# A change to a kernel

A Trainium2 kernel in Tile for eight cores. Each change is traced through the code before it is run; then its result is given, and at the end why.

## The inputs

From the reference program:

~~~python
D_MODEL = 2048
BATCH = 1
SEQ = 512
DEPTH = 2
CHUNK = 64
EPS = 1e-6
NUM_BUCKETS = 32
MAX_DISTANCE = 1024
N_ATTN_HEADS = 16
A_HEADS = N_ATTN_HEADS
A_KV_HEADS = 4
A_HEAD_DIM = D_MODEL // 32
A_WIDTH = A_HEADS * A_HEAD_DIM
A_KV_WIDTH = A_KV_HEADS * A_HEAD_DIM
A_WINDOW = 128
B_HEADS = 4
B_QK_DIM = D_MODEL // 16
B_V_DIM = D_MODEL // 8
B_QK_WIDTH = B_HEADS * B_QK_DIM
B_V_WIDTH = B_HEADS * B_V_DIM
B_CONV = 4
C_HEADS = N_ATTN_HEADS
C_HEAD_DIM = D_MODEL // 16
C_WIDTH = C_HEADS * C_HEAD_DIM
C_LATENT = D_MODEL // 4
C_IDX_HEADS = 8
C_IDX_DIM = D_MODEL // 32
C_TOPK_MAX = 256
C_QUERY_BLOCK = 128
EVEN_WIDTHS = (A_WIDTH, A_KV_WIDTH, A_KV_WIDTH, A_WIDTH,
               B_QK_WIDTH, B_QK_WIDTH, B_V_WIDTH, B_HEADS, B_HEADS, B_V_WIDTH, B_V_WIDTH)
EVEN_IN = sum(EVEN_WIDTHS)
EVEN_OUT = A_WIDTH + B_V_WIDTH
ODD_WIDTHS = (C_WIDTH, C_LATENT, C_IDX_HEADS * C_IDX_DIM, C_IDX_DIM, C_IDX_HEADS, C_WIDTH)
ODD_IN = sum(ODD_WIDTHS)
def setup_float32(seed: int = 0) -> dict:
    key = jax.random.key(0)
    ks = jax.random.split(key, 24)
    ne = (DEPTH + 1) // 2
    no = DEPTH // 2
    f32 = jnp.float32
    def nrm(k, shape, scale):
        return jax.random.normal(k, shape, f32) * scale
    def gain(k, shape):
        return 1.0 + 0.02 * jax.random.normal(k, shape, f32)
    return {
        'x': nrm(ks[0], (BATCH, SEQ, D_MODEL), 1.0),
        'rel_bias': nrm(ks[1], (NUM_BUCKETS, N_ATTN_HEADS), 0.3),
        'norm_even': gain(ks[2], (ne, D_MODEL)),
        'w_in_even': nrm(ks[3], (ne, D_MODEL, EVEN_IN), D_MODEL ** -0.5),
        'a_q_norm': gain(ks[4], (ne, A_HEAD_DIM)),
        'a_k_norm': gain(ks[5], (ne, A_HEAD_DIM)),
        'a_sinks': nrm(ks[6], (ne, A_HEADS), 0.5),
        'b_conv_w': nrm(ks[7], (ne, B_CONV, 2 * B_QK_WIDTH), B_CONV ** -0.5),
        'b_conv_b': nrm(ks[8], (ne, 2 * B_QK_WIDTH), 0.02),
        'b_i_bias': nrm(ks[9], (ne, B_HEADS), 0.1),
        'b_f_bias': jnp.linspace(3.0, 6.0, B_HEADS, dtype=f32)[None, :] + nrm(ks[10], (ne, B_HEADS), 0.1),
        'b_out_norm': gain(ks[11], (ne, B_V_WIDTH)),
        'w_out_even': nrm(ks[12], (ne, EVEN_OUT, D_MODEL), EVEN_OUT ** -0.5),
        'norm_odd': gain(ks[13], (no, D_MODEL)),
        'w_in_odd': nrm(ks[14], (no, D_MODEL, ODD_IN), D_MODEL ** -0.5),
        'c_kv_norm': gain(ks[15], (no, C_LATENT)),
        'c_w_uk': nrm(ks[16], (no, C_LATENT, C_HEAD_DIM), C_LATENT ** -0.5),
        'c_w_uv': nrm(ks[17], (no, C_HEADS, C_LATENT, C_HEAD_DIM), C_LATENT ** -0.5),
        'c_q_norm': gain(ks[18], (no, C_HEAD_DIM)),
        'c_k_norm': gain(ks[19], (no, C_HEAD_DIM)),
        'w_out_odd': nrm(ks[20], (no, C_WIDTH, D_MODEL), C_WIDTH ** -0.5),
    }
def setup_float32(seed=0):
    import zlib
    import numpy as np
    out = dict(_drawn_inputs(seed))
    spreads = {}
    factors = {'norm_even': 4.534,
     'a_q_norm': 8.0,
     'a_k_norm': 8.0,
     'a_sinks': 8.0,
     'b_conv_b': 8.0,
     'b_i_bias': 200.0,
     'b_out_norm': 7.924,
     'norm_odd': 4.739,
     'c_kv_norm': 8.0,
     'c_q_norm': 8.0,
     'c_k_norm': 8.0}
    for name, (base, spread) in spreads.items():
        noise = np.random.default_rng([zlib.crc32(name.encode()), seed]).standard_normal(out[name].shape)
        drawn = base * np.exp(spread * noise) if base else spread * noise
        out[name] = __import__('jax').numpy.asarray(drawn.astype(out[name].dtype))
    for name, factor in factors.items():
        out[name] = (out[name] * factor).astype(out[name].dtype)
    return out
def setup_inputs():
    return {k: jnp.asarray(v).astype(jnp.bfloat16) for k, v in setup_float32(0).items()}
~~~

## The kernel

This version passes the check below. Parts that the changes do not touch are left out, as marked.

~~~python
import math
# ... lines 2 to 7 stand in the diff
ALU = mybir.AluOpType
ACT = mybir.ActivationFunctionType
AX = mybir.AxisListType
G8 = [list(range(8))]
EPS = 1e-6
NEG = -1e30
def input_shard_spec():
# ... lines 15 to 34 stand in the diff
    (3, 3, "cqt0 cqt1 cqt2 cqt3 cvg cva qn1 k1 kn1 gz0 gz1 gz2 gz3 cvL cvs"),
    (3, 4, "mska qT kT1 v1 gzT0 gzT1 idh"),
# ... lines 37 to 48 left out
def _consts():
    i = np.arange(128)
    ident = np.eye(128, dtype=np.float32)
    anti = ident[::-1]
    anti64 = np.zeros((128, 128), np.float32)
# ... lines 54 to 66 left out
    cb = np.concatenate([ident, anti, anti64, head_sel, sel, onehot], 1)
# ... lines 68 to 74 left out
    cf = np.concatenate([ident, upper, mask, dup, np.ones((128, 128)), -np.ones((128, 128))], 1).astype(np.float32)
# ... lines 76 to 80 left out
def kernel(tc, ins, outs):
    nc = tc.nc
    out = outs[0]
    pid = nc.partition_id()
    hp = pid // 2
    par = pid % 2
    cb_np, cf_np, vm_np = _consts()
    cb_d = nc.inline_tensor(cb_np, name="consts_b")
    cf_d = nc.inline_tensor(cf_np, name="consts_f")
    vm_d = nc.inline_tensor(vm_np, name="valid_mask")
    from contextlib import ExitStack
    with ExitStack() as st:
        sb = st.enter_context(tc.sbuf_pool(name="sb", bufs=1))
        wk = st.enter_context(tc.sbuf_pool(name="wk", bufs=2))
# ... lines 95 to 99 left out
        def ar(shape, dt, name):
            size = int(np.prod(shape[1:])) * (4 if dt == F32 else 2)
            size = -(-size // 32) * 32
            a, b = life[name]
            busy = sorted((o, o + n) for o, n, c, d in placed if c <= b and a <= d)
            at = 0
            for lo, hi in busy:
                if lo - at >= size:
                    break
                at = max(at, hi)
            placed.append((at, size, a, b))
            return arena.tile(shape, dt, name=name, offset=at, tag=name)
        def ps(shape, dt=F32, name="ps"):
            return pp.tile(shape, dt, name=name, tag="ps")
        def pg(shape, dt=F32, name="pg"):
            return pp.tile(shape, dt, name=name, tag="pg", bufs=2)
        w_e = ins["w_in_even"].rearrange("b (k p) n -> p (b k) n", p=128)
        xv = ins["x"].rearrange("b (t p) d -> p (b t) d", p=128)
# ... lines 118 to 149 stand in the diff
        nc.gpsimd.dma_start(out=rows2[12:13, 0:64], in_=ins["a_k_norm"][:, :])
        nc.gpsimd.dma_start(out=rows2[12:13, 64:128], in_=ins["a_k_norm"][:, :])
# ... lines 152 to 157 left out
        nc.gpsimd.dma_start(out=gb[:, 1:2], in_=ins["b_f_bias"][:, bass.ds(hp, 1)].partition_broadcast(128).rearrange("p a b -> p (a b)"))
        snk = sb.tile([2, 1], BF, name="snk")
# ... lines 160 to 175 stand in the diff
        nc.sync.dma_start(out=woe[:], in_=ins["w_out_even"].rearrange("b (k p) n -> p (b k) n", p=128))
        w_o = ins["w_in_odd"].rearrange("b (k p) n -> p (b k) n", p=128)
        w_o2 = ins["w_in_odd"].rearrange("b k n -> (b k) n")
        wx = ar([128, 2, 584], BF, "wx")
# ... lines 180 to 186 stand in the diff
        def allgather(mine, every):
# ... lines 188 to 193 stand in the diff
            nc.vector.tensor_scalar(v[:, 0:w], ss, s2 / n, EPS * s2, ALU.mult, ALU.add)
            nc.gpsimd.tensor_tensor(dst, v[:, 0:w], mh[:, 0:w], ALU.pow)
        def bcast_cols(cols, name):
            b = ps([128, 512], name="bc")
            for j in range(4):
                nc.tensor.matmul(b[:, 128 * j:128 * j + 128], cols[:, j:j + 1].to_broadcast([128, 128]), idf, start=True, stop=True)
            o = ar([128, 512], F32, name)
            nc.scalar.copy(o[:], b[:])
            return o
        gt = pg([128, 16], BF)
        nc.tensor.transpose(gt[:], rows[0:16, :], idb[0:16, 0:16])
# ... lines 205 to 213 stand in the diff
            for t in range(4):
                nc.tensor.transpose(tp[:, 128 * t:128 * t + 128], xs[g][:, t, 128 * i:128 * i + 128], idb)
            nc.scalar.activation(hT[k][:, 0, :], tp[:], ACT.Copy, scale=ge[:, k:k + 1])
            nc.vector.scalar_tensor_tensor(hT[k][:, 1, :], tp[:], ge[:, k:k + 1], hT[k][:, 0, :], ALU.mult, ALU.subtract)
# ... lines 218 to 224 stand in the diff
            if k < 15:
                transposes(k + 1)
# ... lines 227 to 234 stand in the diff
        wkv = ar([128, 16, 128], BF, "wkv")
        wukv = ar([128, 4, 384], BF, "wukv")
        def late_loads():
            nc.sync.dma_start(out=wkv[:], in_=w_o[:, :, bass.ds(hp * 128 + 2048, 128)])
            nc.sync.dma_start(out=wq[:], in_=w_o[:, :, bass.ds(pid * 256, 256)])
            nc.sync.dma_start(out=wukv[:, :, 0:128], in_=ins["c_w_uk"].rearrange("b (k p) n -> p (b k) n", p=128))
            uv = ins["c_w_uv"].rearrange("b h c d -> (b h c) d")
            for h in range(2):
                nc.sync.dma_start(
                    out=wukv[:, :, 128 + 128 * h:256 + 128 * h],
                    in_=uv[bass.ds(pid * 1024 + 512 * h, 512), :].rearrange("(k p) n -> p k n", p=128),
# ... lines 246 to 278 stand in the diff
                    for _ in fl:
                        pass
                    return
                left[0] -= 1
                next(fl, None)
        cols = {}
        def small_columns():
            ct = ps([128, 32], BF)
            nc.tensor.transpose(ct[:], rows2[:], idb[0:32, 0:32])
            col = sb.tile([128, 32], F32, name="col")
# ... lines 289 to 297 left out
        hank = ar([128, 2, 512], BF, "hank")
        hank2 = sb.tile([128, 128], BF, name="hank2")
        def t5_bias():
            vec = sb.tile([2, 640], BF, name="vec")
            vp = ps([2, 512])
            nc.tensor.matmul(vp[:], rb[:], onehot[0:32, 0:512], start=True, stop=True)
            vp2 = ps([2, 128])
            nc.tensor.matmul(vp2[:], rb[:], onehot[0:32, 512:640], start=True, stop=True)
            nc.scalar.copy(vec[:, 0:512], vp[:])
            nc.scalar.copy(vec[:, 512:640], vp2[:])
            vd_ = dr.tile([2, 640], BF, name="vecd")
            nc.sync.dma_start(out=vd_[:, :], in_=vec[:])
            va = vd_[:, :]
            for h in range(2):
                nc.sync.dma_start(out=hank2[64 * h:64 * h + 64, :], in_=bass.AP(va.tensor, va.offset + 640 * h + 384, [[1, 64], [1, 128]]))
            for h in range(2):
                nc.sync.dma_start(out=hank[:, h, :], in_=bass.AP(va.tensor, va.offset + 640 * h, [[1, 128], [1, 512]]))
        hbh = ar([128, 512], FH, "hbh")
# ... lines 316 to 323 stand in the diff
            col = cols["col"]
# ... lines 325 to 327 left out
            tokb = ar([128, 4, 136], F32, "tokb")
# ... lines 329 to 341 left out
            yield
            b = ps([128, 512], name="bc")
# ... lines 344 to 365 stand in the diff
            nc.vector.scalar_tensor_tensor(lf, gf[:], 0.0, fln[:], ALU.min, ALU.subtract)
            yield
            Bp = ps([128, 4])
            nc.tensor.matmul(Bp[:], upper, lf, start=True, stop=False)
            for j in range(1, 4):
                nc.tensor.matmul(Bp[:], ones, lfp[:, 3 - j:7 - j], start=False, stop=(j == 3))
            Bc = sb.tile([128, 4], F32, name="Bc")
# ... lines 373 to 379 stand in the diff
                nc.tensor.matmul(arow[:, 128 * j:128 * j + 128], ac[:, j:j + 1], idf, start=True, stop=True)
            zrow = ar([1, 512], F32, "zrow")
# ... lines 382 to 390 stand in the diff
            Mc = ps([128, 4])
            for j in range(4):
                nc.tensor.matmul(Mc[:, j:j + 1], mrow[:, 128 * j:128 * j + 128], ones[0:1, 0:1], start=True, stop=True)
            dg = ar([128, 4, 128], F32, "dg")
# ... lines 395 to 400 left out
            for j in reversed(range(4)):
                if j < 3:
# ... lines 403 to 409 stand in the diff
                nc.tensor.matmul(sp[:, n0:512], k2[:, n0:n0 + 128], q2[:, n0:512], start=True, stop=True)
# ... lines 411 to 454 left out
            nc.vector.tensor_tensor(hbl[:], y[:], hbh[:], ALU.subtract)
# ... lines 456 to 462 stand in the diff
            rsqrt_mean(r3[:], s3[:], 64.0, 12)
            r3v = r3[:].rearrange("p (t h) -> p t h", t=4)
            vv = ar([128, 4, 2, 64], F32, "vv")
# ... lines 466 to 468 left out
            nc.gpsimd.memset(qbd[:], 0.0)
# ... lines 470 to 481 stand in the diff
            for t in range(4):
# ... lines 483 to 485 left out
            for h in range(2):
                hs = slice(64 * h, 64 * h + 64)
# ... lines 488 to 530 left out
            for b in range(2):
# ... lines 532 to 536 left out
                for h in range(2):
                    hs = slice(64 * h, 64 * h + 64)
                    nc.vector.scalar_tensor_tensor(ya[hs, 4 * b:4 * b + 4, :], av[hs, :, h, :], 0.5, oav[hs, 4 * b:4 * b + 4, :], ALU.mult, ALU.mult)
# ... lines 540 to 603 stand in the diff
        nc.gpsimd.memset(a2a[:, :, 2, :], 0.0)
        ga = ar([128, 260], F32, "ga")
# ... lines 606 to 608 left out
        gaa = ar([128, 8, 260], F32, "gaa")
        a2ra = ar([128, 8, 192], F32, "a2ra")
        a2rb = ar([128, 8, 128], F32, "a2rb")
# ... lines 612 to 616 left out
        with tc.collective(replica_groups=G8, shared_outs=[s1a[0][:], s1a[1][:], gaa[:], a2ra[:], a2rb[:]], sems=5) as cc:
            incs = []
            for b in range(2):
                incs.append(cc.remote_dma_broadcast_einops(s1a[b][:], s1h[b][:], remote_sem=cc.sems[b], repeat="R p f -> S p R f"))
# ... lines 621 to 626 left out
            idx_mm(ikp[:], lik, (0,))
# ... lines 628 to 647 stand in the diff
            nc.vector.tensor_copy(a2b[:, :, 0, :], view(iqp[2]))
            idx_mm(iqp[3][:], liq[3], (0, 1))
            nc.scalar.copy(a2b[:, :, 1, :], view(iqp[3]))
            incs.append(cc.remote_dma_broadcast_einops(a2rb[:], a2b[:].rearrange("p s b t -> p s (b t)"), remote_sem=cc.sems[4], rearrange="R p S f -> S p R f"))
            for i, every in enumerate((s1a[0], s1a[1], gaa, a2ra, a2rb)):
                cc.wait_inc(cc.sems[i], incs[i], acquire=[every[:]])
# ... lines 654 to 657 left out
        r1 = sb.tile([128, 4], F32, name="r1")
        korder = [(r, b) for b in range(2) for r in range(8)]
        cv1 = ar([128, 256], F32, "cvL")
# ... lines 661 to 671 left out
        x1m = ar([128, 4, 256], F32, "x1m")
# ... lines 673 to 679 stand in the diff
            nc.vector.tensor_tensor(cv1[:], p[:], R1[:, bass.ds(par * 256, 256)], ALU.mult)
# ... lines 681 to 686 left out
            with tc.collective(replica_groups=G8, shared_outs=[cva[:], ssca[:]], sems=2) as cc:
                a = cc.remote_dma_broadcast_einops(cva[:], cvg[:], remote_sem=cc.sems[0], repeat="R p f -> S p R f")
                b = cc.remote_dma_broadcast_einops(ssca[:], ssc[:], remote_sem=cc.sems[1], repeat="R p f -> S p R f")
                cc.wait_inc(cc.sems[0], a, acquire=[cva[:]])
                cc.wait_inc(cc.sems[1], b, acquire=[ssca[:]])
        sq8 = sb.tile([128, 8], F32, name="sq8")
        def cq(ts):
            for t in ts:
                p = pg([128, 256], name="cp")
                for n, (r, b) in enumerate(korder):
                    nc.tensor.matmul(p[:], s1a[b][:, r, 128 * t:128 * t + 128], wq[:, 2 * r + b, :], start=(n == 0), stop=(n == 15))
                    yield
                nc.scalar.activation(cqt[t][:].rearrange("p h d -> p (h d)"), p[:], ACT.Copy, scale=r1[:, t:t + 1])
                for h in range(2):
                    junk = wk.tile([128, 128], F32, name="junkf")
                    nc.scalar.activation(junk[:], cqt[t][:, h, :], ACT.Square, accum_out=sq8[:, 2 * t + h:2 * t + h + 1])
# ... lines 703 to 745 left out
        def cz():
            for t in range(4):
# ... lines 748 to 753 left out
                th = wk.tile([128, 256], F32, name="thz")
# ... lines 755 to 769 left out
        def run(g, n=10 ** 6):
            for _ in range(n):
                try:
# ... lines 773 to 833 stand in the diff
            src = sp0
            for it in range(16):
# ... lines 836 to 839 left out
                src = work
# ... lines 841 to 853 left out
            nc.vector.tensor_scalar(msk[:], sp0[:], t1[:, 1:2], NEG, ALU.is_lt, ALU.mult)
# ... lines 855 to 872 stand in the diff
            n = 128 * (j + 1)
            l = ps([128, 512], name="l1")
            for c0 in range(0, n, 256):
                c1 = min(c0 + 256, n)
                nc.tensor.matmul(l[:, c0:c1], anti, hank[:, h, 512 - n + c0:512 - n + c1], start=(c0 == 0), stop=False, skip_group_check=True)
# ... lines 878 to 883 stand in the diff
        for r_ in tk:
            if r_ is not None:
                mska = r_
        og, oga, pbs, dgs = {}, {}, {}, {}
        def stage1(j):
# ... lines 889 to 908 left out
        def stage2(j):
# ... lines 910 to 923 left out
            for h in range(2):
                for i in range(j + 1):
# ... lines 926 to 933 stand in the diff
            for r in range(8):
                for h in range(2):
# ... lines 936 to 953 stand in the diff
~~~

## The check

Each version is built for the chip and then run in the instruction-level simulator with its race detector on. The run must end, and the outputs must be finite and agree with the reference within bounds. A version can fail by a data race, a semaphore race, a deadlock, NaN or inf, wrong values, a read of memory that it has not written, or a refusal by the build. The simulator fills memory that was never written with NaN and refuses most reads of bytes that still belong to an earlier tile. Tile gives a tile its slot at its first write; tiles of one tag take their slots in the order in which the code first writes them, while other ready work may be reordered; a deadlock over slots is found when the kernel is built. The race detector takes semaphore waits and drains, with what follows from them, as order. Queue order serves between TensorE's matmuls and transposes, except in the row-tile case below; on another engine it does not order a compute instruction's write after an earlier compute instruction's read, whatever the distance. It also counts as data races, when nothing orders them, two engines on one PSUM bank and 32-partition quadrant, reads included; two matmuls from different row tiles of one tiling mode into one bank and quadrant; and two Pool instructions in which different Q7 cores both read or both write the same 16 partitions, the cores being counted from each operand's start partition. A wait on an engine's compute instruction covers its earlier compute instructions. Most reads of SBUF or PSUM bytes last written under another tensor's name are refused, padding included.

## Change 1, to the kernel above

~~~diff
--- before.py
+++ after.py
@@ -2,6 +2,7 @@
 import numpy as np
 import concourse.bass as bass
 from concourse import mybir
+from concourse.replica_groups import get_cc_xor_peer_info
 BF = mybir.dt.bfloat16
 FH = mybir.dt.float16
 F32 = mybir.dt.float32
@@ -15,20 +16,20 @@
     ax = ("core_a", "core_b", "hbm")
     return {"w_out_even": (None, None, ax), "w_out_odd": (None, None, ax)}
 _LIFE = [
-    (0, 9, "cb cf vmask hank"),
-    (0, 0, "xs0 xs1 xs2 xs3 xs4 xs5 wb0 wb1 wb2 wb3 wb4 wb5 wf0 wf1 wf2 wf3 wf4 wf5"),
+    (0, 9, "cb cbi cf vmask hank"),
+    (0, 0, "xs0 xs1 xs2 xs3 wb0 wb1 wb2 wb3 wf0 wf1 wf2 wf3"),
     (0, 1.9, "hT0 hT1 hT2 hT3 hT4 hT5 hT6 hT7 hT8 hT9 hT10 hT11 hT12 hT13 hT14 hT15 wa wg2 wg3 wg4"),
     (0, 2, "woe xo"),
     (0, 3, "wx"),
     (1, 3, "wq wkv wukv"),
     (2, 3, "wz"),
     (3, 9, "woo"),
-    (1, 1.9, "R0 tokb toka oz oo oa"),
-    (1, 1.2, "xp0 xp1 cv0 cv1 zrow mrow dg"),
-    (1, 1.5, "qk0 qk1 E0 E1 E2 E3"),
+    (1, 1.9, "R0 tokb toka kvb oz oo oa"),
+    (1, 1.2, "xp0 cv0 zrow mrow dg"),
+    (1, 1.5, "qk E0 E1 E2 E3"),
     (1.3, 1.9, "nums nsq SC yb sq3 qn kn vv vs qbd kT ea pt0 pt1 ya"),
     (1, 2, "hbh hbl hah hal hbah hbal"),
-    (2, 2, "haah haal"),
+    (1.6, 2, "haah haal"),
     (2, 9, "x1T x1m"),
     (2, 3, "s1h0 s1h1 s1l0 s1l1 sqx"),
     (3, 3, "a2a a2b a2ra a2rb ga gaa s1a0 s1a1 R1 iks ikT iqa iqb0 iqb1 iwt selw sp0 work top bt msk"),
@@ -118,32 +119,33 @@
         mh = sb.tile([128, 12], F32, name="mh")
         nc.gpsimd.memset(mh[:], -0.5)
         rows = sb.tile([32, 128], BF, name="rows")
-        cb = ar([128, 1664], BF, "cb")
-        groups = [(0, 1), (1, 2), (2, 4), (4, 8), (8, 12), (12, 16)]
+        cbi = ar([128, 128], BF, "cbi")
+        nc.scalar.dma_start(out=cbi[:], in_=cb_d[:, 0:128])
+        nc.scalar.dma_start(out=rows[0:16, :], in_=ins["norm_even"].rearrange("b (k p) -> (b k) p", p=128))
+        groups = [(0, 2), (2, 6), (6, 11), (11, 16)]
         xs, wb, wf, where = [], [], [], {}
         for g, (k0, k1) in enumerate(groups):
             n = k1 - k0
             ks = slice(k0, k1)
             xs.append(ar([128, 4, 128 * n], BF, f"xs{g}"))
             wb.append(ar([128, n, 136], BF, f"wb{g}"))
-            wf.append(ar([128, n, 2, 128], BF, f"wf{g}"))
+            wf.append(ar([128, n, 128], BF, f"wf{g}"))
+            q = nc.sync if g else nc.scalar
             nc.sync.dma_start(out=xs[g][:], in_=xv[:, :, 128 * k0:128 * k1])
-            if g == 0:
-                nc.scalar.dma_start(out=cb[:], in_=cb_d[:, :])
-                nc.sync.dma_start(out=rows[0:16, :], in_=ins["norm_even"].rearrange("b (k p) -> (b k) p", p=128))
-            nc.scalar.dma_start(out=wf[g][:, :, 0, :], in_=w_e[:, ks, bass.ds(hp * 128 + 2560, 128)])
-            nc.sync.dma_start(out=wf[g][:, :, 1, :], in_=w_e[:, ks, bass.ds(hp * 128 + 3072, 128)])
-            nc.scalar.dma_start(out=wb[g][:, :, 0:128], in_=w_e[:, ks, bass.ds(pid * 128 + 3584, 128)])
-            nc.sync.dma_start(out=wb[g][:, :, 128:136], in_=w_e[:, ks, 4608:4616])
+            nc.sync.dma_start(out=wf[g][:], in_=w_e[:, ks, bass.ds(hp * 128 + par * 512 + 2560, 128)])
+            q.dma_start(out=wb[g][:, :, 0:128], in_=w_e[:, ks, bass.ds(pid * 128 + 3584, 128)])
+            q.dma_start(out=wb[g][:, :, 128:136], in_=w_e[:, ks, 4608:4616])
             for k in range(k0, k1):
                 where[k] = (g, k - k0)
+        cb = ar([128, 1664], BF, "cb")
+        nc.sync.dma_start(out=cb[:], in_=cb_d[:, :])
+        cf = ar([128, 768], F32, "cf")
+        nc.sync.dma_start(out=cf[:], in_=cf_d[:, :])
         rows2 = sb.tile([32, 128], BF, name="rows2")
         cw = ins["b_conv_w"].rearrange("b j n -> (b j) n")
         nc.gpsimd.memset(rows2[:], 0.0)
-        nc.gpsimd.dma_start(out=rows2[0:4, :], in_=cw[:, bass.ds(hp * 128, 128)])
-        nc.gpsimd.dma_start(out=rows2[4:8, :], in_=cw[:, bass.ds(hp * 128 + 512, 128)])
-        nc.gpsimd.dma_start(out=rows2[8:9, :], in_=ins["b_conv_b"][:, bass.ds(hp * 128, 128)])
-        nc.gpsimd.dma_start(out=rows2[9:10, :], in_=ins["b_conv_b"][:, bass.ds(hp * 128 + 512, 128)])
+        nc.gpsimd.dma_start(out=rows2[0:4, :], in_=cw[:, bass.ds(hp * 128 + par * 512, 128)])
+        nc.gpsimd.dma_start(out=rows2[8:9, :], in_=ins["b_conv_b"][:, bass.ds(hp * 128 + par * 512, 128)])
         nc.gpsimd.dma_start(out=rows2[10:11, :], in_=ins["b_out_norm"][:, bass.ds(pid * 128, 128)])
         nc.gpsimd.dma_start(out=rows2[11:12, 0:64], in_=ins["a_q_norm"][:, :])
         nc.gpsimd.dma_start(out=rows2[11:12, 64:128], in_=ins["a_q_norm"][:, :])
@@ -160,16 +162,15 @@
         nc.gpsimd.dma_start(out=snk[:], in_=ins["a_sinks"][:, bass.ds(pid * 2, 2)].rearrange("b (h o) -> (b h) o", o=1))
         rb = sb.tile([32, 2], BF, name="rb")
         nc.gpsimd.dma_start(out=rb[:], in_=ins["rel_bias"][:, bass.ds(pid * 2, 2)])
-        wa = ar([128, 16, 256], BF, "wa")
-        nc.sync.dma_start(out=wa[:, :, 0:128], in_=w_e[:, :, bass.ds(pid * 128, 128)])
-        nc.sync.dma_start(out=wa[:, :, 128:192], in_=w_e[:, :, bass.ds(hp * 64 + 1024, 64)])
-        nc.sync.dma_start(out=wa[:, :, 192:256], in_=w_e[:, :, bass.ds(hp * 64 + 1280, 64)])
-        cf = ar([128, 768], F32, "cf")
-        nc.sync.dma_start(out=cf[:], in_=cf_d[:, :])
         wg = {}
-        for f, c0 in ((4, 5640), (3, 4616), (2, 1536)):
+        for f, c0 in ((4, 5640), (3, 4616)):
             wg[f] = ar([128, 16, 128], BF, f"wg{f}")
             nc.sync.dma_start(out=wg[f][:], in_=w_e[:, :, bass.ds(pid * 128 + c0, 128)])
+        wa = ar([128, 16, 192], BF, "wa")
+        nc.sync.dma_start(out=wa[:, :, 0:128], in_=w_e[:, :, bass.ds(pid * 128, 128)])
+        nc.sync.dma_start(out=wa[:, :, 128:192], in_=w_e[:, :, bass.ds(hp * 64 + par * 256 + 1024, 64)])
+        wg[2] = ar([128, 16, 128], BF, "wg2")
+        nc.sync.dma_start(out=wg[2][:], in_=w_e[:, :, bass.ds(pid * 128 + 1536, 128)])
         xo = ar([128, 4, 256], BF, "xo")
         nc.sync.dma_start(out=xo[:], in_=xv[:, :, bass.ds(pid * 256, 256)])
         woe = ar([128, 16, 256], BF, "woe")
@@ -180,7 +181,8 @@
         nc.sync.dma_start(out=wx[:], in_=w_o2[bass.ds(pid * 256, 256), 2560:3144].rearrange("(k p) n -> p k n", p=128))
         vmask = ar([128, 512], F32, "vmask")
         nc.sync.dma_start(out=vmask[:], in_=vm_d[bass.ds(pid, 1), :].partition_broadcast(128).rearrange("p a b -> p (a b)"))
-        idb, anti, anti64, hsel = (cb[:, 128 * i:128 * i + 128] for i in range(4))
+        _, anti, anti64, hsel = (cb[:, 128 * i:128 * i + 128] for i in range(4))
+        idb = cbi[:]
         sels = [[cb[:, 512 + 256 * a + 128 * e:640 + 256 * a + 128 * e] for e in range(2)] for a in range(2)]
         onehot = cb[:, 1024:1664]
         idf, upper, dmask, dupm, ones, nones = (cf[:, 128 * i:128 * i + 128] for i in range(6))
@@ -188,6 +190,13 @@
             with tc.collective(replica_groups=G8, shared_outs=[every], sems=1) as cc:
                 inc = cc.remote_dma_broadcast_einops(every, mine, remote_sem=cc.sems[0], repeat="R p f -> S p R f")
                 cc.wait_inc(cc.sems[0], inc, acquire=[every])
+        def swap(both, slot):
+            with tc.collective(replica_groups=G8, shared_outs=[both], sems=1) as cc:
+                for arm in tc.SwitchCoreId([mybir.EngineType.Pool]):
+                    peer = get_cc_xor_peer_info(arm.logical, 1, node_id_4=arm.node_id_4)
+                    mine = slot(arm.logical % 2)
+                    cc.remote_dma(mine, mine, remote_sem=cc.sems[0], pid=peer.peer_pid, routing_id=peer.peer_routing_id, dma_engine_mask=peer.peer_dma_mask)
+                    cc.wait_inc(cc.sems[0], peer.peer_dma_mask.bit_count(), acquire=[both])
         def rsqrt_mean(dst, ss, n, w, scale=1.0):
             v = wk.tile([128, 12], F32, name="rsv")
             s2 = scale ** -2
@@ -205,9 +214,9 @@
         ge = sb.tile([128, 16], F32, name="ge")
         nc.vector.tensor_copy(ge[:], gt[:])
         hT = [ar([128, 2, 512], BF, f"hT{k}") for k in range(16)]
-        ssq = sb.tile([128, 4, 6], F32, name="ssq")
+        ssq = sb.tile([128, 4, 4], F32, name="ssq")
         acc = [ps([128, 136], name="acc") for _ in range(4)]
-        fb = [ps([128, 512], name="fb") for _ in range(2)]
+        fb = ps([128, 512], name="fb")
         def transposes(k):
             g, i = where[k]
             tp = pg([128, 512], BF, name="tp")
@@ -218,7 +227,7 @@
             if k == groups[g][1] - 1:
                 n = groups[g][1] - groups[g][0]
                 for t in range(4):
-                    junk = wk.tile([128, 512], BF, name="junk")
+                    junk = wk.tile([128, 640], BF, name="junk")
                     nc.scalar.activation(junk[:, 0:128 * n], xs[g][:, t, :], ACT.Square, accum_out=ssq[:, t, g:g + 1])
         transposes(0)
         for k in range(16):
@@ -227,8 +236,7 @@
             g, i = where[k]
             for z in range(2):
                 se = dict(start=(k == 0 and z == 0), stop=(k == 15 and z == 1))
-                for f in range(2):
-                    nc.tensor.matmul(fb[f][:], wf[g][:, i, f, :], hT[k][:, z, :], **se)
+                nc.tensor.matmul(fb[:], wf[g][:, i, :], hT[k][:, z, :], **se)
                 for t in range(4):
                     nc.tensor.matmul(acc[t][:], hT[k][:, z, 128 * t:128 * t + 128], wb[g][:, i, :], **se)
         wq = ar([128, 16, 256], BF, "wq")
@@ -246,33 +254,50 @@
                 )
         r0 = sb.tile([128, 4], F32, name="r0")
         R0 = ar([128, 512], F32, "R0")
-        toka = ar([128, 4, 256], F32, "toka")
+        toka = ar([128, 4, 128], F32, "toka")
+        kvb = ar([128, 2, 4, 64], F32, "kvb")
         gates = {}
+        xp1 = []
+        hbah = ar([128, 8, 512], FH, "hbah")
+        hbal = ar([128, 8, 512], FH, "hbal")
+        def gate(f, name):
+            b = pg([128, 512], name="gz")
+            for k in range(16):
+                for z in range(2):
+                    nc.tensor.matmul(b[:], wg[f][:, k, :], hT[k][:, z, :], start=(k == 0 and z == 0), stop=(k == 15 and z == 1))
+                    yield
+            o = ar([128, 512], F32, name)
+            nc.vector.tensor_tensor(o[:], b[:], R0[:], ALU.mult)
+            th = wk.tile([128, 512], F32, name="th")
+            nc.scalar.activation(th[:], o[:], ACT.Tanh, scale=0.5)
+            if f == 3:
+                nc.vector.scalar_tensor_tensor(gates[4][:], th[:], 1.0, gates[4][:], ALU.add, ALU.mult)
+            else:
+                nc.vector.scalar_tensor_tensor(o[:], th[:], 1.0, o[:], ALU.add, ALU.mult)
+            gates[f] = o
         def filler():
-            for t in range(4):
-                a = pg([128, 256], name="acca")
+            yield from gate(4, "oz")
+            yield from gate(3, "oo")
+            for t in range(4):
+                a = pg([128, 192], name="acca")
                 for k in range(16):
                     for z in range(2):
                         nc.tensor.matmul(a[:], hT[k][:, z, 128 * t:128 * t + 128], wa[:, k, :], start=(k == 0 and z == 0), stop=(k == 15 and z == 1))
                         yield
-                nc.scalar.activation(toka[:, t, :], a[:], ACT.Copy, scale=r0[:, t:t + 1])
-            for f, name in ((4, "oz"), (3, "oo"), (2, "oa")):
-                b = pg([128, 512], name="gz")
-                for k in range(16):
-                    for z in range(2):
-                        nc.tensor.matmul(b[:], wg[f][:, k, :], hT[k][:, z, :], start=(k == 0 and z == 0), stop=(k == 15 and z == 1))
+                nc.scalar.activation(toka[:, t, :], a[:, 0:128], ACT.Copy, scale=r0[:, t:t + 1])
+                nc.scalar.activation(kvb[:, bass.ds(par, 1), t, :].squeeze(1), a[:, 128:192], ACT.Copy, scale=r0[:, t:t + 1])
+            yield from gate(2, "oa")
+            xp1.extend(ps([128, 512], name="xp1") for _ in range(2))
+            for b in range(2):
+                for t in range(4):
+                    nc.tensor.matmul(xp1[b][:, 128 * t:128 * t + 128], xo[:, t, 128 * b:128 * b + 128], idb, start=(t == 0), stop=False, skip_group_check=True)
+            for src in (hbah, hbal):
+                for b in range(2):
+                    for r in range(8):
+                        nc.tensor.matmul(xp1[b][:], woe[:, 8 + r, 128 * b:128 * b + 128], src[:, r, :], start=False, stop=False, skip_group_check=True)
                         yield
-                o = ar([128, 512], F32, name)
-                nc.vector.tensor_tensor(o[:], b[:], R0[:], ALU.mult)
-                th = wk.tile([128, 512], F32, name="th")
-                nc.scalar.activation(th[:], o[:], ACT.Tanh, scale=0.5)
-                if f == 3:
-                    nc.vector.scalar_tensor_tensor(gates[4][:], th[:], 1.0, gates[4][:], ALU.add, ALU.mult)
-                else:
-                    nc.vector.scalar_tensor_tensor(o[:], th[:], 1.0, o[:], ALU.add, ALU.mult)
-                gates[f] = o
         fl = filler()
-        left = [128 + 96]
+        left = [64 + 128 + 32 + 32]
         def fill(n):
             for _ in range(n):
                 if left[0] == 0:
@@ -316,8 +341,6 @@
         hbl = ar([128, 512], FH, "hbl")
         hah = ar([128, 512], FH, "hah")
         hal = ar([128, 512], FH, "hal")
-        hbah = ar([128, 8, 512], FH, "hbah")
-        hbal = ar([128, 8, 512], FH, "hbal")
         haah = ar([128, 8, 512], FH, "haah")
         haal = ar([128, 8, 512], FH, "haal")
         def mlstm():
@@ -344,22 +367,10 @@
             for j in range(4):
                 nc.tensor.matmul(b[:, 128 * j:128 * j + 128], r0[:, j:j + 1].to_broadcast([128, 128]), idf, start=True, stop=True)
             nc.scalar.copy(R0[:], b[:])
-            qk, xps, cs = [], [], []
-            def conv(f):
-                xp = ar([128, 515], F32, f"xp{f}")
-                nc.gpsimd.memset(xp[:, 0:3], 0.0)
-                nc.vector.tensor_tensor(xp[:, 3:515], fb[f][:], R0[:], ALU.mult)
-                c = ar([128, 512], F32, f"cv{f}")
-                nc.vector.tensor_scalar(c[:], xp[:, 0:512], col[:, 4 * f:4 * f + 1], col[:, 8 + f:9 + f], ALU.mult, ALU.add)
-                for j in range(1, 4):
-                    nc.vector.scalar_tensor_tensor(c[:], xp[:, j:j + 512], col[:, 4 * f + j:4 * f + j + 1], c[:], ALU.mult, ALU.add)
-                cs.append(c)
-            def silu2(f):
-                th = wk.tile([128, 512], F32, name="th")
-                nc.scalar.activation(th[:], cs[f][:], ACT.Tanh, scale=0.5)
-                o = ar([128, 512], F32, f"qk{f}")
-                nc.vector.scalar_tensor_tensor(o[:], th[:], 1.0, cs[f][:], ALU.add, ALU.mult)
-                qk.append(o)
+            qk = ar([128, 2, 512], F32, "qk")
+            xp = ar([128, 515], F32, "xp0")
+            c = ar([128, 512], F32, "cv0")
+            nc.gpsimd.memset(xp[:, 0:3], 0.0)
             lfp = sb.tile([128, 7], F32, name="lfp")
             nc.gpsimd.memset(lfp[:, 0:3], 0.0)
             lf = lfp[:, 3:7]
@@ -373,7 +384,10 @@
             nc.vector.tensor_copy(Bc[:], Bp[:])
             ac = sb.tile([128, 4], F32, name="ac")
             nc.vector.tensor_tensor(ac[:], gi[:], Bc[:], ALU.subtract)
-            conv(0)
+            nc.vector.tensor_tensor(xp[:, 3:515], fb[:], R0[:], ALU.mult)
+            nc.vector.tensor_scalar(c[:], xp[:, 0:512], col[:, 0:1], col[:, 8:9], ALU.mult, ALU.add)
+            for j in range(1, 4):
+                nc.vector.scalar_tensor_tensor(c[:], xp[:, j:j + 512], col[:, j:j + 1], c[:], ALU.mult, ALU.add)
             yield
             arow = ps([1, 512])
             for j in range(4):
@@ -382,9 +396,10 @@
             nc.gpsimd.memset(zrow[:], 0.0)
             mrow = ar([1, 512], F32, "mrow")
             nc.vector.tensor_tensor_scan(mrow[:], zrow[:], arow[:], 0.0, ALU.add, ALU.max)
-            silu2(0)
-            conv(1)
-            silu2(1)
+            th = wk.tile([128, 512], F32, name="th")
+            nc.scalar.activation(th[:], c[:], ACT.Tanh, scale=0.5)
+            nc.vector.scalar_tensor_tensor(qk[:, bass.ds(par, 1), :].squeeze(1), th[:], 1.0, c[:], ALU.add, ALU.mult)
+            swap(qk[:], lambda s: qk[:, s, :])
             yield
             nM = ps([128, 512])
             nc.tensor.matmul(nM[:], nones[0:1, :], mrow[:], start=True, stop=True)
@@ -403,7 +418,7 @@
                     nc.scalar.activation(E[j][:, 128 * j + 128:512], nM[:, 128 * j + 128:512], ACT.Exp, bias=ac[:, j:j + 1])
                 nc.scalar.activation(E[j][:, 128 * j:128 * j + 128], dg[:, j, :], ACT.Exp, bias=ac[:, j:j + 1])
             yield
-            q2, k2 = qk
+            q2, k2 = qk[:, 0, :], qk[:, 1, :]
             for j in reversed(range(4)):
                 sp = ps([128, 512], name="sp")
                 n0 = 128 * j
@@ -456,7 +471,8 @@
         def swa():
             col = cols["col"]
             sq3 = ar([128, 4, 192], F32, "sq3")
-            nc.scalar.activation(sq3[:], toka[:, :, 0:192], ACT.Square)
+            nc.scalar.activation(sq3[:, :, 0:128], toka[:], ACT.Square)
+            nc.scalar.activation(sq3[:, :, 128:192], kvb[:, 0], ACT.Square)
             s3 = sb.tile([128, 12], F32, name="s3")
             nc.vector.tensor_reduce(s3[:], sq3[:].rearrange("p t (h d) -> p (t h) d", d=64), AX.X, ALU.add)
             r3 = sb.tile([128, 12], F32, name="r3")
@@ -470,12 +486,12 @@
             kT = ar([128, 576], F32, "kT")
             nc.gpsimd.memset(kT[:, 0:64], 0.0)
             for a in range(2):
-                nc.gpsimd.tensor_copy(vv[:, :, a, :], toka[:, :, 192:256])
+                nc.vector.tensor_copy(vv[:, :, a, :], kvb[:, 1])
             qn = ar([128, 4, 2, 64], F32, "qn")
-            nc.vector.tensor_tensor(qn[:], toka[:, :, 0:128].rearrange("p t (h d) -> p t h d", d=64), r3v[:, :, 0:2].unsqueeze(3).to_broadcast([128, 4, 2, 64]), ALU.mult)
+            nc.vector.tensor_tensor(qn[:], toka[:].rearrange("p t (h d) -> p t h d", d=64), r3v[:, :, 0:2].unsqueeze(3).to_broadcast([128, 4, 2, 64]), ALU.mult)
             kn = ar([128, 4, 2, 64], F32, "kn")
             for a in range(2):
-                nc.vector.tensor_tensor(kn[:, :, a, :], toka[:, :, 128:192], r3v[:, :, 2:3].to_broadcast([128, 4, 64]), ALU.mult)
+                nc.vector.tensor_tensor(kn[:, :, a, :], kvb[:, 0], r3v[:, :, 2:3].to_broadcast([128, 4, 64]), ALU.mult)
             yield
             qp = ps([128, 8, 64], name="qp")
             kp = ps([128, 512], name="kp")
@@ -540,64 +556,71 @@
             yaf = ya[:].rearrange("p c q -> p (c q)")
             nc.scalar.copy(hah[:], yaf)
             nc.vector.tensor_tensor(hal[:], yaf, hah[:], ALU.subtract)
+        def gather(cc, i, mine, every):
+            return cc.remote_dma_broadcast_einops(every[:], mine[:], remote_sem=cc.sems[i], repeat="R p f -> S p R f")
         m, s = mlstm(), swa()
-        fill(8)
+        fill(6)
         small_columns()
         next(m)
-        fill(16)
+        fill(8)
+        next(m)
+        fill(6)
+        t5_bias()
+        late_loads()
+        fill(6)
+        next(m)
+        fill(4)
         next(m)
         fill(8)
-        t5_bias()
-        late_loads()
-        fill(24)
         next(m)
+        fill(14)
+        next(m)
+        fill(6)
+        next(m)
+        fill(6)
+        next(m)
+        fill(40)
+        next(m)
+        fill(20)
+        next(m, None)
+        with tc.collective(replica_groups=G8, shared_outs=[hbah[:], hbal[:]], sems=2) as cc:
+            i0 = gather(cc, 0, hbh, hbah)
+            i1 = gather(cc, 1, hbl, hbal)
+            cc.wait_inc(cc.sems[0], i0, acquire=[hbah[:]])
+            cc.wait_inc(cc.sems[1], i1, acquire=[hbal[:]])
+        fill(70)
+        swap(kvb[:], lambda s: kvb[:, s])
+        wz = ar([128, 16, 256], BF, "wz")
         fill(12)
-        next(m)
-        fill(16)
-        next(m)
-        fill(48)
-        next(m)
         next(s)
-        fill(12)
-        next(m)
+        fill(10)
         next(s)
         fill(8)
-        next(m)
         next(s)
-        fill(20)
-        next(m)
+        fill(14)
         next(s)
-        fill(200)
-        next(m, None)
-        wz = ar([128, 16, 256], BF, "wz")
+        fill(6)
+        next(s, None)
         nc.sync.dma_start(out=wz[:], in_=w_o[:, :, bass.ds(pid * 256 + 3144, 256)])
-        with tc.collective(replica_groups=G8, shared_outs=[hbah[:], hbal[:], haah[:], haal[:]], sems=4) as cc:
-            def send(i, mine, every):
-                return cc.remote_dma_broadcast_einops(every[:], mine[:], remote_sem=cc.sems[i], repeat="R p f -> S p R f")
-            i0 = send(0, hbh, hbah)
-            i1 = send(1, hbl, hbal)
-            next(s, None)
-            next(s, None)
-            i2 = send(2, hah, haah)
-            i3 = send(3, hal, haal)
-            for i, (inc, every) in enumerate(((i0, hbah), (i1, hbal), (i2, haah), (i3, haal))):
-                cc.wait_inc(cc.sems[i], inc, acquire=[every[:]])
+        with tc.collective(replica_groups=G8, shared_outs=[haah[:], haal[:]], sems=2) as cc:
+            i0 = gather(cc, 0, hah, haah)
+            i1 = gather(cc, 1, hal, haal)
+            cc.wait_inc(cc.sems[0], i0, acquire=[haah[:]])
+            cc.wait_inc(cc.sems[1], i1, acquire=[haal[:]])
+        fill(300)
         col, g64 = cols["col"], cols["g64"]
         x1T = ar([128, 2, 512], F32, "x1T")
         s1h = [ar([128, 512], FH, f"s1h{b}") for b in range(2)]
         s1l = [ar([128, 512], FH, f"s1l{b}") for b in range(2)]
         sqx = ar([128, 2, 512], F32, "sqx")
-        xp1 = [ps([128, 512], name="xp1") for _ in range(2)]
-        for b in range(2):
-            for t in range(4):
-                nc.tensor.matmul(xp1[b][:, 128 * t:128 * t + 128], xo[:, t, 128 * b:128 * b + 128], idb, start=(t == 0), stop=False, skip_group_check=True)
-        for src, base in ((hbah, 8), (hbal, 8), (haah, 0), (haal, 0)):
+        for src in (haah, haal):
             for b in range(2):
                 for r in range(8):
-                    nc.tensor.matmul(xp1[b][:], woe[:, base + r, 128 * b:128 * b + 128], src[:, r, :], start=False, stop=(src is haal and r == 7), skip_group_check=True)
+                    nc.tensor.matmul(xp1[b][:], woe[:, r, 128 * b:128 * b + 128], src[:, r, :], start=False, stop=(src is haal and r == 7), skip_group_check=True)
         for b in range(2):
             nc.scalar.activation(s1h[b][:], xp1[b][:], ACT.Copy, scale=g64[:, b:b + 1])
             nc.vector.scalar_tensor_tensor(s1l[b][:], xp1[b][:], g64[:, b:b + 1], s1h[b][:], ALU.mult, ALU.subtract)
+        for b in range(2):
             nc.scalar.activation(sqx[:, b, :], xp1[b][:], ACT.Square)
         a2a = ar([128, 8, 3, 64], F32, "a2a")
         a2b = ar([128, 8, 2, 64], F32, "a2b")
@@ -628,20 +651,20 @@
             idx_mm(iqp[0][:], liq[0], (0,))
             idx_mm(iqp[1][:], liq[1], (0,))
             idx_mm(ikp[:], lik, (1,))
-            sx = pg([128, 4])
-            for t in range(4):
-                for b in range(2):
-                    nc.tensor.matmul(sx[:, t:t + 1], sqx[:, b, 128 * t:128 * t + 128], ones[:, 0:1], start=(b == 0), stop=(b == 1))
-            nc.vector.tensor_copy(ga[:, 256:260], sx[:])
             nc.scalar.copy(ga[0:64, 0:256], ikp[0:64, 0:256])
             nc.vector.tensor_copy(ga[64:128, 0:256], ikp[64:128, 256:512])
-            incs.append(cc.remote_dma_broadcast_einops(gaa[:], ga[:], remote_sem=cc.sems[2], repeat="R p f -> S p R f"))
             view = lambda p: p[:].rearrange("p (s t) -> p s t", t=64)
             idx_mm(iqp[0][:], liq[0], (1,))
             nc.scalar.copy(a2a[:, :, 0, :], view(iqp[0]))
             idx_mm(iwp[:], liw, (0, 1))
             nc.vector.tensor_copy(a2a[0:8, :, 2, :], view(iwp))
             idx_mm(iqp[1][:], liq[1], (1,))
+            sx = pg([128, 4])
+            for t in range(4):
+                for b in range(2):
+                    nc.tensor.matmul(sx[:, t:t + 1], sqx[:, b, 128 * t:128 * t + 128], ones[:, 0:1], start=(b == 0), stop=(b == 1))
+            nc.vector.tensor_copy(ga[:, 256:260], sx[:])
+            incs.append(cc.remote_dma_broadcast_einops(gaa[:], ga[:], remote_sem=cc.sems[2], repeat="R p f -> S p R f"))
             nc.scalar.copy(a2a[:, :, 1, :], view(iqp[1]))
             incs.append(cc.remote_dma_broadcast_einops(a2ra[:], a2a[:].rearrange("p s b t -> p s (b t)"), remote_sem=cc.sems[3], rearrange="R p S f -> S p R f"))
             idx_mm(iqp[2][:], liq[2], (0, 1))
@@ -673,7 +696,7 @@
         cqt = [ar([128, 2, 128], F32, f"cqt{t}") for t in range(4)]
         gz = [ar([128, 256], FH, f"gz{t}") for t in range(4)]
         def ckv():
-            p = pg([128, 256], name="cvp")
+            p = ps([128, 256], name="cvp")
             for n, (r, b) in enumerate(korder):
                 nc.tensor.matmul(p[:], wkv[:, 2 * r + b, :], s1a[b][:, r, bass.ds(par * 256, 256)], start=(n == 0), stop=(n == 15))
                 yield
@@ -773,61 +796,7 @@
                     next(g)
                 except StopIteration:
                     return
-        g_ckv, g_cq0, g_cq1 = ckv(), cq((0, 1)), cq((2, 3))
-        ss1 = sb.tile([128, 4], F32, name="ss1")
-        nc.vector.tensor_reduce(ss1[:], gaa[:, :, 256:260].rearrange("p r t -> p t r"), AX.X, ALU.add)
-        rsqrt_mean(r1[:], ss1[:], 2048.0, 4, scale=64.0)
-        run(g_ckv, 16)
-        R1 = bcast_cols(r1, "R1")
-        nc.vector.tensor_tensor(gaa[:, 0:4, 0:256], gaa[:, 0:4, 0:256], gaa[:, 4:8, 0:256], ALU.add)
-        nc.vector.tensor_tensor(gaa[:, 0:2, 0:256], gaa[:, 0:2, 0:256], gaa[:, 2:4, 0:256], ALU.add)
-        iks = ar([128, 256], F32, "iks")
-        nc.vector.tensor_tensor(iks[:], gaa[:, 0, 0:256], gaa[:, 1, 0:256], ALU.add)
-        ikT = ar([128, 512], F32, "ikT")
-        for b in range(2):
-            for a in range(2):
-                nc.vector.tensor_tensor(ikT[64 * a:64 * a + 64, 256 * b:256 * b + 256], iks[64 * b:64 * b + 64, :], R1[64 * b:64 * b + 64, 256 * b:256 * b + 256], ALU.mult)
-        run(g_ckv)
-        iqb = [ar([128, 2, 2, 64], F32, f"iqb{i}") for i in range(2)]
-        for i in range(2):
-            nc.gpsimd.memset(iqb[i][:], 0.0)
-        for i, a2r in enumerate((a2ra, a2rb)):
-            nc.vector.tensor_tensor(a2r[:, 0:4, :], a2r[:, 0:4, :], a2r[:, 4:8, :], ALU.add)
-            nc.vector.tensor_tensor(a2r[:, 0:2, :], a2r[:, 0:2, :], a2r[:, 2:4, :], ALU.add)
-            for h in range(2):
-                hs = slice(64 * h, 64 * h + 64)
-                v = a2r[hs, :, 0:128].rearrange("p r (f t) -> p r f t", f=2)
-                nc.vector.tensor_tensor(iqb[i][hs, :, h, :], v[:, 0], v[:, 1], ALU.add)
-            if i == 0:
-                iwt = ar([8, 2, 64], F32, "iwt")
-                for a in range(2):
-                    nc.vector.tensor_tensor(iwt[:, a, :], a2r[0:8, 0, 128:192], a2r[0:8, 1, 128:192], ALU.add)
-        run(g_cq0)
-        iwq = ps([128, 8])
-        nc.tensor.matmul(iwq[:], iwt[:].rearrange("p a t -> p (a t)"), idf[0:8, 0:8], start=True, stop=True)
-        iws = sb.tile([128, 4], F32, name="iws")
-        iwv = iwq[:].rearrange("p (b h) -> p b h", h=2)
-        for h in range(2):
-            nc.vector.tensor_copy(iws[64 * h:64 * h + 64, :], iwv[64 * h:64 * h + 64, :, h])
-        selw = ar([128, 4, 128], F32, "selw")
-        nc.vector.tensor_tensor(selw[:], dupm.unsqueeze(1).to_broadcast([128, 4, 128]), iws[:].unsqueeze(2).to_broadcast([128, 4, 128]), ALU.mult)
-        score = ps([128, 512], name="score")
-        rl = []
-        for b in range(4):
-            ip = ps([128, 512], name="ip")
-            nc.tensor.matmul(ip[:], iqb[b // 2][:, b % 2].rearrange("p h t -> p (h t)"), ikT[:], start=True, stop=True)
-            rl.append(wk.tile([128, 512], F32, name="rl"))
-            if b % 2:
-                nc.scalar.activation(rl[b][:], ip[:], ACT.Relu)
-            else:
-                nc.vector.tensor_scalar(rl[b][:], ip[:], 0.0, None, ALU.max)
-            if b:
-                nc.tensor.matmul(score[:], selw[:, b - 1, :], rl[b - 1][:], start=(b == 1), stop=False)
-        nc.tensor.matmul(score[:], selw[:, 3, :], rl[3][:], start=False, stop=True)
         sp0 = ar([128, 256], F32, "sp0")
-        for a in range(2):
-            hs, cs_ = slice(64 * a, 64 * a + 64), slice(256 * a, 256 * a + 256)
-            nc.vector.tensor_tensor(sp0[hs, :], score[hs, cs_], vmask[hs, cs_], ALU.add)
         work = ar([128, 256], F32, "work")
         top = ar([128, 128], F32, "top")
         def topk():
@@ -855,18 +824,77 @@
             mska = ar([128, 8, 256], BF, "mska")
             allgather(msk[:], mska[:])
             yield mska
+        g_ckv, g_cq0, g_cq1 = ckv(), cq((0, 1)), cq((2, 3))
+        ss1 = sb.tile([128, 4], F32, name="ss1")
+        nc.vector.tensor_reduce(ss1[:], gaa[:, :, 256:260].rearrange("p r t -> p t r"), AX.X, ALU.add)
+        rsqrt_mean(r1[:], ss1[:], 2048.0, 4, scale=64.0)
+        run(g_ckv, 16)
+        run(g_cq0)
+        R1 = bcast_cols(r1, "R1")
+        nc.vector.tensor_tensor(gaa[:, 0:4, 0:256], gaa[:, 0:4, 0:256], gaa[:, 4:8, 0:256], ALU.add)
+        nc.vector.tensor_tensor(gaa[:, 0:2, 0:256], gaa[:, 0:2, 0:256], gaa[:, 2:4, 0:256], ALU.add)
+        iks = ar([128, 256], F32, "iks")
+        nc.vector.tensor_tensor(iks[:], gaa[:, 0, 0:256], gaa[:, 1, 0:256], ALU.add)
+        ikT = ar([128, 512], F32, "ikT")
+        for b in range(2):
+            for a in range(2):
+                nc.vector.tensor_tensor(ikT[64 * a:64 * a + 64, 256 * b:256 * b + 256], iks[64 * b:64 * b + 64, :], R1[64 * b:64 * b + 64, 256 * b:256 * b + 256], ALU.mult)
+        run(g_cq1)
+        run(g_ckv)
+        iqb = [ar([128, 2, 2, 64], F32, f"iqb{i}") for i in range(2)]
+        for i in range(2):
+            nc.gpsimd.memset(iqb[i][:], 0.0)
+        for i, a2r in enumerate((a2ra, a2rb)):
+            nc.vector.tensor_tensor(a2r[:, 0:4, :], a2r[:, 0:4, :], a2r[:, 4:8, :], ALU.add)
+            nc.vector.tensor_tensor(a2r[:, 0:2, :], a2r[:, 0:2, :], a2r[:, 2:4, :], ALU.add)
+            for h in range(2):
+                hs = slice(64 * h, 64 * h + 64)
+                v = a2r[hs, :, 0:128].rearrange("p r (f t) -> p r f t", f=2)
+                nc.vector.tensor_tensor(iqb[i][hs, :, h, :], v[:, 0], v[:, 1], ALU.add)
+            if i == 0:
+                iwt = ar([8, 2, 64], F32, "iwt")
+                for a in range(2):
+                    nc.vector.tensor_tensor(iwt[:, a, :], a2r[0:8, 0, 128:192], a2r[0:8, 1, 128:192], ALU.add)
         tk = topk()
         gq, gk, gzg, gr = qnorm(), kv(), cz(), residual()
-        for _ in range(2):
-            next(tk)
-        run(g_cq1)
-        run(gr)
+        run(gzg, 20)
+        iwq = ps([128, 8])
+        nc.tensor.matmul(iwq[:], iwt[:].rearrange("p a t -> p (a t)"), idf[0:8, 0:8], start=True, stop=True)
+        iws = sb.tile([128, 4], F32, name="iws")
+        iwv = iwq[:].rearrange("p (b h) -> p b h", h=2)
+        for h in range(2):
+            nc.vector.tensor_copy(iws[64 * h:64 * h + 64, :], iwv[64 * h:64 * h + 64, :, h])
+        selw = ar([128, 4, 128], F32, "selw")
+        nc.vector.tensor_tensor(selw[:], dupm.unsqueeze(1).to_broadcast([128, 4, 128]), iws[:].unsqueeze(2).to_broadcast([128, 4, 128]), ALU.mult)
+        score = ps([128, 512], name="score")
+        rl = []
+        for b in range(4):
+            ip = ps([128, 512], name="ip")
+            nc.tensor.matmul(ip[:], iqb[b // 2][:, b % 2].rearrange("p h t -> p (h t)"), ikT[:], start=True, stop=True)
+            rl.append(wk.tile([128, 512], F32, name="rl"))
+            if b % 2:
+                nc.scalar.activation(rl[b][:], ip[:], ACT.Relu)
+            else:
+                nc.vector.tensor_scalar(rl[b][:], ip[:], 0.0, None, ALU.max)
+            run(gzg, 4)
+            if b:
+                nc.tensor.matmul(score[:], selw[:, b - 1, :], rl[b - 1][:], start=(b == 1), stop=False)
+        nc.tensor.matmul(score[:], selw[:, 3, :], rl[3][:], start=False, stop=True)
+        for a in range(2):
+            hs, cs_ = slice(64 * a, 64 * a + 64), slice(256 * a, 256 * a + 256)
+            nc.vector.tensor_tensor(sp0[hs, :], score[hs, cs_], vmask[hs, cs_], ALU.add)
         next(gq)
-        for _ in range(4):
-            next(tk)
+        run(gzg, 10)
+        next(tk)
+        next(gq)
         run(gk, 17)
+        next(tk)
+        run(gzg, 8)
+        next(gk)
         run(gq)
+        run(gzg, 8)
         run(gk)
+        next(tk)
         order = [(3, 0), (3, 1), (2, 0), (2, 1), (1, 0), (1, 1), (0, 0), (0, 1)]
         lb = {}
         def logits(j, h):
@@ -878,6 +906,7 @@
                 nc.tensor.matmul(l[:, c0:c1], qT[:, h, 128 * j:128 * j + 128], kT1[:, c0:c1], start=False, stop=False, skip_group_check=True)
             lb[j, h] = l
         run(gzg)
+        run(gr)
         for j, h in order[:6]:
             logits(j, h)
         mska = None
@@ -926,8 +955,7 @@
                     nc.tensor.matmul(op_[:, h, :], v1[:, i, 128 * h:128 * h + 128], pts[h][:, 128 * i:128 * i + 128], start=(i == 0), stop=(i == j))
             for h in range(2):
                 nc.vector.tensor_tensor(og[j][:, h, :], op_[:, h, :], gzT[h][:, 128 * j:128 * j + 128], ALU.mult)
-            oga[j] = ar([128, 8, 256], FH, f"oga{j}")
-            allgather(og[j][:].rearrange("p h t -> p (h t)"), oga[j][:])
+            send(3 - j, og[j][:].rearrange("p h t -> p (h t)"), oga[j][:])
         ov = out.rearrange("b (t p) (r c) -> p (b t) r c", p=128, c=256)
         def stage3(t):
             fp = ps([128, 256], name="fp")
@@ -936,18 +964,25 @@
                     nc.tensor.matmul(fp[:], oga[t][:, r, 128 * h:128 * h + 128], woo[:, 2 * r + h, :], start=(r == 0 and h == 0), stop=(r == 7 and h == 1))
             fo = ar([128, 256], BF, f"fo{t}")
             nc.vector.tensor_tensor(fo[:], fp[:], x1m[:, t, :], ALU.add)
-            fa_ = ar([128, 8, 256], BF, f"foa{t}")
-            allgather(fo[:], fa_[:])
-            nc.sync.dma_start(out=ov[:, t, :, :], in_=fa_[:])
-        stage1(3)
-        stage1(2)
-        stage2(3)
-        stage1(1)
-        stage2(2)
-        stage1(0)
-        stage2(1)
-        stage3(3)
-        stage2(0)
-        stage3(2)
-        stage3(1)
-        stage3(0)
+            send(7 - t, fo[:], foa[t][:])
+            nc.sync.dma_start(out=ov[:, t, :, :], in_=foa[t][:])
+        for j in range(4):
+            oga[j] = ar([128, 8, 256], FH, f"oga{j}")
+        foa = [ar([128, 8, 256], BF, f"foa{t}") for t in range(4)]
+        bufs = [oga[3 - i] for i in range(4)] + [foa[3 - i] for i in range(4)]
+        with tc.collective(replica_groups=G8, shared_outs=[t[:] for t in bufs], sems=8) as cc:
+            def send(i, mine, every):
+                inc = cc.remote_dma_broadcast_einops(every, mine, remote_sem=cc.sems[i], repeat="R p f -> S p R f")
+                cc.wait_inc(cc.sems[i], inc, acquire=[every])
+            stage1(3)
+            stage1(2)
+            stage2(3)
+            stage1(1)
+            stage2(2)
+            stage1(0)
+            stage2(1)
+            stage3(3)
+            stage2(0)
+            stage3(2)
+            stage3(1)
+            stage3(0)
~~~

### Trace

**1. Hunks in the diff's order.**
- Import of `get_cc_xor_peer_info`.
- `_LIFE`: `cbi`, `kvb` and one `qk` appear; `xp1`/`cv1` leave; `haah haal` start at 1.6 instead of 2.
- Loads: four groups instead of six, `wf` halved, identity in `cbi`; `cb`, `cf`, `wg`, `wa` loads reordered; `wa` is 192 wide.
- `swap`: pair exchange with one semaphore.
- `ssq` 4 wide, `fb` one bank, `junk` 640 wide.
- `filler` reordered: gates 4 and 3, `toka`/`kvb`, gate 2, then half of `xp1`.
- mLSTM convolution: one stream, then `swap(qk[:])`.
- `swa` reads `kvb`.
- Schedule: two gathers of two semaphores each instead of one of four.
- `sx` moved later; `cvp` moves from `pg` to `ps`; `topk`, `cz`, `residual` reordered.
- The tail uses one collective with eight semaphores.

**2. Groups and loads.** `groups = [(0, 2), (2, 6), (6, 11), (11, 16)]` covers k = 0..15. The sizes are 2, 4, 5, 5, so `junk[:, 0:128 * n]` reaches exactly 640. `ssq[:, t, g:g + 1]` uses g = 0..3, so all four columns are written (at k = 1, 5, 10, 15). The reader of `ssq` is left out. `rows[0:16]` is loaded before the `gt` transpose, which reads `rows[0:16, :]` with `idb[0:16, 0:16]` from `cbi`. That tile has its own DMA, so every `idb` reader has a writer under its name.

**3. Do the columns match?** Even cores load 2560 + 128·hp (q), odd cores 3072 + 128·hp (k). For pid 5: hp = 2, par = 1, start 2560 + 256 + 512 = 3328, which is k of head 2. `rows2[0:4]` and `[8:9]` take the same +512·par. The convolution reads `col[:, j:j + 1]` and `col[:, 8:9]`, matching. Rows 4:8 and 9 keep the memset's zero, so they are written. For `wa`, hp·64 + par·256 + 1024 gives k at 1024 and v at 1280. The values are right if the exchange fills the other slot.

**4. `swap`.** Core 4 writes slot 0 and core 5 slot 1 through `qk[:, bass.ds(par, 1), :].squeeze(1)`. Each arm sends `slot(arm.logical % 2)` to the same slot of core `logical ^ 1`. Incoming bytes go to the slot the receiver did not write, so the peer's write and the local one are disjoint. Can the peer's write land while an older tile owns those bytes? `shared_outs=[both]` names the whole buffer, as in `allgather`, so the readiness exchange covers both slots. The wait count is `peer.peer_dma_mask.bit_count()`: one increment per selected DMA engine, in agreement with the Trainium skill's account in "DMA: Bandwidth & Descriptors" that each participating engine posts its own +1 after its data. The builder's exact remote count is not printed. Readers follow `acquire=[both]`.

**5. Filler count.** Yields: 32 + 32 + 128 + 32 + 32 = 256 = `left`. Cumulative fills: 6, 14, 20, 26, 30, 38, 52, 58, 64, 104, 124, then 194 after `fill(70)`.
- `R0` is written in the second `next(m)`, at 14. Gate 4 reads it on resumption 33. Closed.
- The last `kvb` write follows yield 192, on resumption 193. `fill(70)` reaches 194, so all four t are written before `swap(kvb[:], ...)`.
- Gate 4 is complete at 33 and gate 3 folds into it at 65. The ninth `next(m)` is at 104.
- Gate 2 is complete at 225, inside `fill(14)` (224 to 238), before the fourth `next(s)`. Previously it was completed by `fill(200)`, after the fourth, so it is not late.
- `xp1` reads of `hbah` start after 224; that gather is at 124. `fill(300)` drains 244 to 256 before the `haah` matmuls.

**6. Generator calls.** `m`: nine `next(m)` and one with None, before and after, with no yield changed in the diff. `s`: before, four plus two with None; now four plus one. Does the fifth call reach `hah`? Only one yield of `swa` is printed; the rest is left out. Four yields would make the old second None empty; five would leave `hah` unwritten. The printed lines do not decide it.

**7. PSUM slots.** `pg` has two buffers. The initial `ps` claim falls from 4 + 2 to 4 + 1. `xp1` now holds two `ps` banks during the end of `swa`. Its release needs `haah`, hence `swa`'s end, so a cycle would arise only if `swa` there needs more banks at once than remain. Those tiles are left out, and no printed line shows such a need. The accumulation: `start=(t == 0)` clears the bank, t = 1..3 overwrite other columns with clear bits, and later matmuls add. This fits the zero-region rule in the Trainium skill's "PSUM — Partial Sum Buffer". Other groups use other tiles, so other banks.

**8. Lifetimes.** `haah` from 1.6 may share bytes with `qk` and `E*` (to 1.5); mLSTM has ended before that gather. `wz` (from 2) may share with `hT`, `wa`, `wg*`; its DMA follows resumption 225, and the remaining filler reads `woe`, `xo`, `hbah`, `hbal`, whose lives reach 2. `oa` is consumed by `swa` earlier in the code. The full space total cannot be formed; `wf`, `wa`, `xp1` and `cv1` shrink it, while `haah`/`haal` add 16 KiB over 1.6 to 1.9.

**9. Engines.** `vv` is now copied by VectorE from SBUF, which is legal, and the Pool copy is gone. `kvb` is written by ScalarE from PSUM. Neither output is a narrow PSUM write.

**10. `sx` and the index part.** `ga[:, 256:260]` is still written before `ga` is sent. `incs` stays s1a0, s1a1, gaa, a2ra, a2rb, matching the zip with `cc.sems[i]`. Moving `cvp` to `ps` matters: its 16 matmuls stay unread while the `cq` tiles of `pg` run, so `pg` is free for them.

**11. Late order.** `topk` closes over `sp0`, written before the first `next(tk)`. Three `next(tk)` replace six; the `for r_ in tk` loop takes the rest. A second `next(gq)` and a `next(gk)` after 17 steps need yields in left-out lines. `run(gzg)` and `run(gr)` finish before the logits, which take six banks.

**12. Tail collective.** `bufs[3 - j]` is `oga[j]` and `bufs[7 - t]` is `foa[t]`; `send(3 - j, ...)` and `send(7 - t, ...)` match: j = 3 → 0, t = 3 → 4, t = 0 → 7. Each semaphore is used once. Could readiness for `foa` wait on a tile still used in the stages? Its life row is left out. The passing order already wrote `foa3` before `stage2(0)` read `v1`; whether it or the others overlay a tile in use is not shown. `send` is bound before `stage2` is called.

**13. Weighing.** No printed line leads to a certain fault. The remaining doubts are the call count of `swa`, readiness of `foa` (a deadlock), and the bank count beside `xp1`; all rest on left-out lines. The riskiest new access is the `kvb` read in `swa`, closed by `cc.wait_inc(..., acquire=[both])` after 194 filler steps. The forecast is a pass.

Verdict before the run: it passes the check (chance of passing: 66 in 100).

### Result

The version failed with a semaphore race.

~~~text
concourse.bass_interp.WorkerRaceCondition: Worker process crashed during simulation: 1 (exit code 1), 2 (exit code 1), 3 (exit code 1), 5 (exit code 1), 6 (exit code 1), 7 (exit code 1), 8 (exit code 1)
Worker 1 raised bass_rust.SemaphoreRace: core 4 (I-1798) increments semaphore 255:monotonic_255 from 18 to 20 and is ordered neither after Pool (I-673)'s wait for it >= 16 nor after core 0 (I-662) (incremented it to 2), core 7 (I-662) (incremented it to 4), core 2 (I-662) (incremented it to 6), core 5 (I-662) (incremented it to 8), core 4 (I-662) (incremented it to 10), core 1 (I-662) (incremented it to 12), core 6 (I-662) (incremented it to 14), core 3 (I-662) (incremented it to 16), which that wait counted: on hardware it may land first and be what that wait saw instead.
(The other workers' errors are in this exception's `raised`, and on stderr.)
~~~

## Why change 1 failed

Another version passed the same check. Against the failing version:

~~~diff
--- before.py
+++ after.py
@@ -191,7 +191,7 @@
                 inc = cc.remote_dma_broadcast_einops(every, mine, remote_sem=cc.sems[0], repeat="R p f -> S p R f")
                 cc.wait_inc(cc.sems[0], inc, acquire=[every])
         def swap(both, slot):
-            with tc.collective(replica_groups=G8, shared_outs=[both], sems=1) as cc:
+            with tc.collective(replica_groups=G8, shared_outs=[both], sems=1, alternate_barrier_sems=True) as cc:
                 for arm in tc.SwitchCoreId([mybir.EngineType.Pool]):
                     peer = get_cc_xor_peer_info(arm.logical, 1, node_id_4=arm.node_id_4)
                     mine = slot(arm.logical % 2)
~~~

The run failed on the collective's own readiness semaphore, `monotonic_255`, not on `cc.sems`. By the message, on core 0 eight increments by I-662 of 2 each make 16, which Pool (I-673) waits for. One unnamed increment makes 18, then core 4's I-1798 makes 20. Since 16 is the first total on it and the repair touches only `swap`, the first barrier is that of `swap(qk[:], lambda s: qk[:, s, :])`, the first collective in the printed code. The next one there is the `hbah`/`hbal` gather; I-1798 would be the signal of the next `G8` collective, which may stand in left-out lines.

The rule comes from the message: a later increment must be ordered after the earlier wait or after the increments that it counted. `swap` declares `replica_groups=G8`, so all eight cores signal, yet data moves only to `peer.peer_pid`. After the barrier core 4 receives data from core 5 alone. Core 0's barrier signal was sent before core 0's wait, so nothing from core 0 tells core 4 that this wait has passed. Nor does `cc.wait_inc` cure this: it counts only the partner's data.

`alternate_barrier_sems=True`, by its name and the passing run, gives the next barrier another semaphore. A core returning to the first has then counted every core's signal on the second, sent after its first wait. That orders the events, a cure rather than silence.

On a chip, harm would need a first-round signal to core 0 to land after core 4's next-round one (not run).

The trace in hindsight. Step 4 went wrong. It wrote that `shared_outs=[both]` "names the whole buffer, as in `allgather`, so the readiness exchange covers both slots", and then checked only `cc.sems[0]`. It assumed that the exchange's own semaphore is as safe to reuse after a pair transfer as after an all-to-all.

The printed code showed the difference: `G8` in the group, a single `cc.remote_dma` to `peer.peer_pid`, and another `G8` collective later. In the kernel before the change every printed collective moved data among all eight cores; each core's data follows its own barrier wait, and a core that needs all of it likely signals again only afterwards.

Step 13's "No printed line leads to a certain fault" was false for the same reason: the lines of `swap` and the later `G8` collective were printed. It named the `kvb` read as riskiest and closed it with the `acquire`, which orders that read but not a non-partner's next barrier signal. Its doubts about the `swa` call count, the `foa` readiness and the banks beside `xp1` are no faults: the passing version keeps those lines. The filler sums in step 5 (124, 194, 256) recount correctly.

To carry over. When a collective over all cores carries data only between pairs, check what orders a non-partner's next barrier signal after this core's wait on the same barrier semaphore, or after the increments which that wait counted; `cc.wait_inc` with `acquire=` does not.
